# A change to a kernel

A Trainium2 kernel in raw Bass. Each change is traced through the code before it is run; then its result is given, and at the end why.

## The inputs

From the reference program:

~~~python
D_MODEL = 1024
BATCH = 1
SEQ = 256
DEPTH = 1
RET_WIDTH = D_MODEL
RET_HEADS = 8
RET_HEAD_DIM = RET_WIDTH // RET_HEADS
RET_CHUNK = 128
ROPE_BASE = 10000.0
LRU_WIDTH = D_MODEL
LRU_BLOCKS = 8
LRU_BLOCK_DIM = LRU_WIDTH // LRU_BLOCKS
LRU_C = 8.0
CONV_WIDTH = 4
MIX_WIDTH = RET_WIDTH + LRU_WIDTH
IN_SPLITS = (RET_WIDTH, 2 * RET_WIDTH, 3 * RET_WIDTH, 4 * RET_WIDTH, 4 * RET_WIDTH + LRU_WIDTH)
IN_WIDTH = 4 * RET_WIDTH + 2 * LRU_WIDTH
NORM_EPS = 1e-6
DEPTH_2 = 2
CTX_LEN = 256
GRID_W = 64
N_BRANCH = 3
BRANCH_W = D_MODEL // 2
HEAD_DIM = 64
ML_HEADS = 4
ML_HEAD_DIM = BRANCH_W // ML_HEADS
ML_CHUNK = 64
GQA_HEADS = BRANCH_W // HEAD_DIM
GQA_KV_HEADS = 2
GQA_GROUP = GQA_HEADS // GQA_KV_HEADS
NA_HEADS = BRANCH_W // HEAD_DIM
NA_WIN_R = 8
NA_WIN_C = 16
Q_BLOCK = 128
ROPE_THETA = 10000.0
FFN_DIM = ((8 * D_MODEL // 3 + 127) // 128) * 128
CONV_K = 3
EPS = 1e-6
IN_SPLITS_2 = tuple(sum(IN_SIZES[:i + 1]) for i in range(len(IN_SIZES) - 1))
def setup_inputs(seed=0):
    out = dict(first_inputs(seed))
    for name, value in second_inputs(seed + 1).items():
        if name != "x":
            out[name + "_2"] = value
    return out
def setup_inputs(seed=0):
    import zlib
    import numpy as np
    out = dict(_drawn_inputs(seed))
    spreads = {}
    factors = {'conv_b': 2.829,
     'gate_a_b': 34.225,
     'gate_x_b': 23.445,
     'g_post_ffn_2': 2.762,
     'g_ml_out_2': 3.097,
     'g_q_2': 8.0,
     'g_k_2': 8.0,
     'na_rpb_2': 25.557,
     'conv_b_2': 5.458}
    for name, (base, spread) in spreads.items():
        noise = np.random.default_rng([zlib.crc32(name.encode()), seed]).standard_normal(out[name].shape)
        drawn = base * np.exp(spread * noise) if base else spread * noise
        out[name] = jnp.asarray(drawn.astype(out[name].dtype))
    for name, factor in factors.items():
        out[name] = (out[name] * factor).astype(out[name].dtype)
    return out
~~~

## The kernel

This version passes the check below. Parts that the changes do not touch are left out, as marked.

~~~python
from contextlib import ExitStack
import numpy as np
import concourse.bass as bass
from concourse import mybir
F32 = mybir.dt.float32
F32R = mybir.dt.float32r
ACT = mybir.ActivationFunctionType
ALU = mybir.AluOpType
AX = mybir.AxisListType
P = 128
D = 1024
KD = D // P
T = 256
NT = T // P
TT = 2 * T
COLS = 512
# ... lines 17 to 22 left out
MOD_BLOCKS = 6 * D // P
# ... lines 24 to 28 left out
HEADS = 8
MH = 4
AH = 8
# ... lines 32 to 34 left out
FB = FF // P
# ... lines 36 to 52 left out
_TAB = [("ident", 128), ("causal", 128), ("anticausal", 128), ("rope_cos", 2 * HD),
        ("rope_sin", 2 * HD)]
TAT, NTAB = {}, 0
# ... lines 56 to 95 left out
USED_COLS = [KV_COLS if name == "w_in_2" and c == 0 else COLS for name, _, c, _ in stream()]
# ... lines 97 to 103 left out
    at = [8, 9, 10, 12, 15, 18, 21, 24, 27, 30, 34, 37, 40, 42, 43, 44]
# ... lines 105 to 124 left out
    before = (EARLY_MODS - slot + EARLY_SLOTS - 1) // EARLY_SLOTS
    return slot, before + n // MOD_SLOTS + 1, j - MOD_SLOTS if n >= MOD_SLOTS else slot + EARLY_SLOTS * (before - 1)
def build(nc, wst, mods_in, c_in, x_in, ctx_in, vec_in, tab_in, rot_in, decay_in, gatew_in, rowg_in, gout_in, bias_in, out, plan,
# ... lines 128 to 130 left out
    KB = 1024
    def sb(name, shape, at, dt=F32):
        return nc.alloc_sbuf_tensor_at(name, shape, dt, offset=base + int(at))
    resid = [sb("resid_c", [P, NT, D], 0), sb("resid_x", [P, NT, D], 8 * KB)]
    hT_hi = sb("hT_hi", [P, 2, KD, T], 16 * KB, F32R)
    hT_lo = sb("hT_lo", [P, 2, KD, T], 32 * KB, F32R)
    w_raw = sb("w_raw", [P, RING, KP * COLS], 48 * KB)
    w_hi = sb("w_hi", [P, RING, KP, COLS], 64 * KB, F32R)
    w_lo = sb("w_lo", [P, RING, KP, COLS], 80 * KB, F32R)
    up_hi = sb("up_hi", [P, KD, T], 16 * KB + UP_AT, F32R)
    up_lo = sb("up_lo", [P, KD, T], 32 * KB + UP_AT, F32R)
    R = 96 * KB
    C = R + 88.0625 * KB
    decay = sb("decay", [P, HEADS, T], 0)
    xT_hi = sb("xT_hi", [P, KD, T], 16 * KB, F32R)
    xT_lo = sb("xT_lo", [P, KD, T], 24 * KB, F32R)
    gatew = sb("gatew", [P, 2, HEADS, P], 32 * KB)
    xc = sb("xc", [P, HEADS, T], 40 * KB)
    mix_hi = sb("mix_hi", [P, 2 * KD, T], R, F32R)
    mix_lo = sb("mix_lo", [P, 2 * KD, T], R + 16 * KB, F32R)
    lru_r = sb("lru_r", [P, HEADS, T], R)
    lru_i = sb("lru_i", [P, HEADS, T], R + 16 * KB)
    qT = sb("qT", [P, HEADS, T], R + 32 * KB)
    kT = sb("kT", [P, HEADS, T], R + 40 * KB)
    v1 = sb("v1", [P, NT, D], R + 48 * KB)
    sg = sb("sg", [P, NT, D], R + 56 * KB)
    glT = sb("glT", [P, HEADS, T], R + 73 * KB)
    rot = sb("rot", [P, 2, T], R + 81 * KB)
    rot_tmp = sb("rot_tmp", [P, 2, T], R + 83 * KB)
    sT = sb("sT", [P, 2, 3 * P], R + 85 * KB)
# ... lines 161 to 166 stand in the diff
    o_mix = sb("o_mix", [P, 2 * NT, D], S)
    merged = sb("merged", [P, KD, TT], S)
    aq = sb("aq", [P, 2 * NT, BW], S)
    ak = sb("ak", [P, 2 * NT, P], S + 8 * KB)
# ... lines 171 to 189 left out
    junk_nv = sb("junk_nv", [P, D], R + 84.0625 * KB)
# ... lines 191 to 198 left out
    o_ffn = [sb("o_ffn_c", [P, NT, D], 24 * KB), sb("o_ffn_x", [P, NT, D], 40 * KB)]
    at = [C]
# ... lines 201 to 211 left out
    c_rows = small("c_rows", [P, 2, D])
    mod_w = small("mod_w", [P, MOD_SLOTS, D])
# ... lines 214 to 217 left out
    ss = small("ss", [P, 64])
    rs = small("rs", [P, 64])
    att = small("att", [P, 4, 4])
    eps = small("eps", [P, 1])
# ... lines 222 to 225 left out
    gain_mix = sb("gain_mix", [P, 2, D], R + 56.0625 * KB)
    gain_ffn = sb("gain_ffn", [P, 2, D], rows_at)
    junk_mix = sb("junk_mix", [P, 4, COLS], R + 16 * KB)
    nqT_lo = [sb(f"nqT_lo{j}", [P, TT], rows_at + (4 + 2 * j) * KB if j < 3 else R + 38 * KB, F32R) for j in range(4)]
    diag = sb("diag", [P, 2 * NT, P], rows_at + 8 * KB)
    conv = sb("conv", [P, 4, TT], rows_at)
    up_tok = sb("up_tok", [P, NT, COLS], R + 84 * KB)
    lam = sb("lam", [P, 4, HEADS], rows_at)
    bnst = sb("bnst", [P, 4, 8], rows_at + 128)
    onrm = sb("onrm", [P, 2, T], rows_at + 1 * KB)
    mod_w2 = sb("mod_w2", [P, D], rows_at + 4 * KB)
# ... lines 237 to 241 left out
    junk_gate, junk_ga = sb("junk_gate", [P, D], R + 48.0625 * KB), sb("junk_ga", [P, D], R + 56.0625 * KB)
    junk_mk = sb("junk_mk", [P, D], R + 24 * KB)
    ident = tab[:, TAT["ident"]:TAT["ident"] + P]
    def o_of(which, t):
        return o_mix[:, t, :] if which == "mix" else o_ffn[t // 2][:, t % 2, :]
# ... lines 247 to 274 left out
    def normed_pair(x, l, which, gi, p):
        of = groups(l, which)[gi]
        if l == LAYERS - 1 and which == "ffn":
            return (up_hi if x is hT_hi else up_lo)[:, 2 * p:2 * p + 2, (of[0] - NT) * P:(of[0] - NT + len(of)) * P]
        return x[:, of[0] // 2, 2 * p:2 * p + 2, of[0] % 2 * P:of[0] % 2 * P + len(of) * P]
# ... lines 280 to 288 stand in the diff
        return l == 0 and which == "ffn"
    def halved(l, which):
        return l > 0 or which == "ffn"
    def ntmp_pair(l, which, gi, p):
        w = len(groups(l, which)[gi]) * P
# ... lines 294 to 376 left out
    ctx_loaded = es.enter_context(nc.semaphore("ctx_loaded"))
# ... lines 378 to 388 left out
        def next(self, key):
            self.n += 1
            plan[(self.name, key)] = (self.name, self.n)
            return self.sem, 1
        def at(self, key):
            assert planning or (self.name, key) in plan, (self.name, key)
            name, n = plan.get((self.name, key), (self.name, 1))
            return by_name[name], n
# ... lines 397 to 467 left out
    root_ready = Counter("root_ready")
# ... lines 469 to 474 left out
    diag_ready = Counter("diag_ready")
    inv_ready = Counter("inv_ready")
    left_ready = Counter("left_ready")
    right_ready = Counter("right_ready")
# ... lines 479 to 521 left out
    def drained_at(key):
        b, n = plan.get(("bank", key), (0, 1))
        return bank_drained[b], n
    def ffn_lag(l):
        last = l == LAYERS - 1
# ... lines 527 to 541 left out
        def next(self):
            return self.tell(self.chain, self.chain.n)
        def tell(self, counter, key):
            inc = counter.next(key)
            self.at = counter.name, counter.n
            return inc
# ... lines 548 to 551 left out
        def last(self):
            return by_name[self.at[0]], self.at[1]
        def mark(self, counter, key):
            plan[(counter.name, key)] = self.at
    A, W = Steps("act_chain"), Steps("dve_chain")
    with nc.Block() as block:
        @block.sync
        def _(sp):
            sp.dma_start(resid[1][:, 1, :], x_in[:, 1, :]).then_inc(x_loaded[1], 16)
# ... lines 561 to 568 left out
            def load_gain(l, which):
# ... lines 570 to 574 left out
                for c in range(2 if l == 0 else 1):
                    row = gain_rows[gain_index(l, which), c, :, :].rearrange("k p -> (k p)").unsqueeze(0)
                    sp.dma_start(dst[:, 1 - c, :], row.to_broadcast([P, D])).then_inc(gain_loaded, 16)
# ... lines 578 to 611 left out
        def _(pe):
# ... lines 613 to 721 left out
            def ret_scores(h):
# ... lines 723 to 727 left out
                mm.then_inc(*filled(("rs", h)))
            def ret_out(h):
                pe.wait_ge(*drained_at(("rs", h)))
# ... lines 731 to 742 left out
            def norm_T(l, which, gi, pool="rot", pairs=range(KD // 2)):
                of = groups(l, which)[gi]
                if not by_rows(l, which):
                    for t in of:
                        pe.wait_ge(*diag_ready.at((l, which, t)))
                by_tile = which == "mix" and (gi == 1 or l == 0)
                if by_tile:
                    homes = [take(pe, ("nT", l, which, gi, p), pool) for p in range(KD // 2)]
                    for n, t in enumerate(of):
                        for p in range(KD // 2):
                            if p % 2 == 0:
                                pe.wait_ge(*(right_ready if p else left_ready).at((l, which, t)))
# ... lines 755 to 759 left out
                for p in () if by_tile else pairs:
                    if p % 2 == 0 and by_rows(l, which):
                        for t in of:
                            pe.wait_ge(*(right_ready if p else left_ready).at((l, which, t)))
# ... lines 764 to 830 left out
            def retention_early():
                for s in range(6):
                    if s < 4:
                        ret_scores(s)
                    if 1 <= s <= 4:
                        pe.wait_ge(*drained_at((("in", 4), 1)))
# ... lines 837 to 840 left out
            def retention_late():
# ... lines 842 to 844 left out
                pe.wait_ge(*drained_at((("in", 10), 1)))
# ... lines 846 to 866 left out
            def out_last():
                at = pieces[0]
                for t in range(NT):
                    for c in range(2):
                        key = (("out", c), t)
                        for p in range(2):
                            n = at + 2 * c + p
                            pieces[0] = max(pieces[0], n + 1)
                            if t == 0:
                                pe.wait_ge(hi_ready, n + 1)
                                pe.wait_ge(lo_ready, n + 1)
                                pe.wait_ge(*drained_at(("ry", 5 + KP * p)))
# ... lines 879 to 911 left out
            for c in range(2):
                if c == 1:
                    norm_T(0, "mix", 0, "ret")
                gemm_tok(("out", c), [0, 1], mix_hi, mix_lo, tiles=4, opens=False, closes=False,
                         inputs=None if c else lambda p: drained_at(("ry", KP * p + KP - 1)))
            out_last()
            for l in range(LAYERS):
# ... lines 919 to 951 left out
                def attention(kind, v_, prob):
                    if kind == "na":
                        pe.wait_ge(*drained_at((("nv", l), 3)))
                        pe.wait_ge(*drained_at((("nq", l), 4 // (512 // (TT - qs.start)) - 1)))
                    else:
                        pe.wait_ge(*drained_at(("gkT", l, 1)))
# ... lines 958 to 977 left out
                    def a_out(h, t):
                        heads = together(kind, l, t)
                        pe.wait_ge(*drained_at((kind, "t", l, h + heads - 1, t)))
# ... lines 981 to 1005 left out
                gemm_by_groups(first, l, "mix")
# ... lines 1007 to 1047 left out
                def ml_out(h, d):
                    if h == 0 and d == 0:
                        pe.wait_ge(*drained_at((("mv", l), 3)))
# ... lines 1051 to 1092 left out
                def turn_mlstm():
                    pe.wait_ge(*ml_y.at(l))
                    for h in range(MH):
                        ps = take(pe, ("my", l, h), "ret")
                        for t in q_tts:
                            mm = pe.transpose(ps[:, t * P:(t + 1) * P], ptmp[:, t, h * P:(h + 1) * P], ident)
# ... lines 1099 to 1111 left out
                def turn_up():
                    for t in q_tts:
                        pe.wait_ge(*drained_at((("upt", l), t)))
                    for g in range(2):
                        ps = take(pe, (("up", l, 0), g))
                        for j in range(2):
                            for n, t in enumerate(q_tts):
                                mm = pe.transpose(ps[:, (2 * j + n) * P:(2 * j + n + 1) * P],
                                                  up_tok[:, n, (2 * g + j) * P:(2 * g + j + 1) * P], ident)
                        mm.then_inc(*filled((("up", l, 0), g)))
                    yield
                if last:
                    gemm_by_groups([((("upt", l), t), "acc", [(slice(0, COLS), slice(0, COLS), slice(t * P, (t + 1) * P))], False)
# ... lines 1125 to 1138 left out
        def _(act):
            a = nc.scalar
            def split_hi(upto):
                while hi_done[0] < min(upto, NPIECES):
# ... lines 1143 to 1147 left out
                    a.activation(w_hi[:, p % RING, :, used], w_raw[:, p % RING, :].rearrange("p (k n) -> p k n", k=KP)[:, :, used],
                                 ACT.Copy).then_inc(hi_ready, 1)
# ... lines 1150 to 1152 left out
            act.dma_start(resid[1][:, 0, :], x_in[:, 0, :]).then_inc(x_loaded[0], 16)
            act.wait_ge(*eps_ready.at(0))
            a.activation(rs[:, 60:61], eps[:], ACT.Sqrt).then_inc(*A.next())
            act.wait_ge(x_loaded[0], 16)
            a.activation(xn1[:, 0, :], resid[1][:, 0, :], ACT.Square, accum_out=ss[:, 0:1]).then_inc(*A.next())
            act.wait_ge(*A.last())
            act.wait_ge(*square_ready.at(0))
            a.activation(rs[:, 0:2], ss[:, 0:2], ACT.Sqrt, scale=1.0 / D, bias=eps[:]).then_inc(*A.tell(root_ready, "b1"))
            act.wait_ge(*xn_inv.at(0))
            a.activation(xn1[:, 1, 0:COLS], resid[1][:, 1, 0:COLS], ACT.Copy, scale=rs[:, 3:4]).then_inc(*A.tell(xn_left, 0))
            act.wait_ge(vec_loaded, 16)
            for g in range(KD // 2):
# ... lines 1165 to 1167 left out
                for j in range(2):
                    k = 2 * g + j
                    a.activation(xT_hi[:, k, :], ps[:, j * T:(j + 1) * T], ACT.Copy, scale=V("norm_in_g", k))\
                        .then_inc(*(A.tell(xT_hi_ready, g) if j else A.next()))
            a.activation(lam[:, 0, :], V("lambda", 0, HEADS), ACT.Abs).then_inc(*A.next())
            act.wait_ge(*A.last())
            a.activation(lam[:, 1, :], lam[:, 0, :], ACT.Exp, scale=-1.0).then_inc(*A.next())
            act.wait_ge(*A.last())
            a.activation(lam[:, 2, :], lam[:, 1, :], ACT.Ln, bias=1.0).then_inc(*A.tell(lam_ready, 0))
            split_hi(RING + 2)
            def lru_in(c):
                for g in range(2):
# ... lines 1180 to 1182 left out
                    for j in range(2):
                        n = 4 * c + 2 * g + j
                        a.activation(xc[:, n, :], psum(key)[:, j * T:(j + 1) * T], ACT.Identity, scale=V("conv_w", 24 + n),
                                     bias=V("conv_b", n)).then_inc(*(A.tell(taps_begun, n // 2) if j else A.next()))
            def lru_gate(n):
# ... lines 1188 to 1190 left out
                a.activation(lru_r[:, n, :], psum(key)[:, 0:T], ACT.Sigmoid, bias=V("gate_a_b", n)).then_inc(*A.next())
                a.activation(lru_i[:, n, :], psum(key)[:, T:2 * T], ACT.Sigmoid, bias=V("gate_x_b", n)).then_inc(*A.drain(key))
            def swap(c, dst, i):
                for g in range(2):
# ... lines 1195 to 1199 left out
                    a.activation(dst[0:HD, b:b + 2, :], ps[HD:P, :, :], ACT.Copy).then_inc(*A.next())
                    a.activation(dst[HD:P, b:b + 2, :], ps[0:HD, :, :], ACT.Copy).then_inc(*A.tell(swapped, key))
# ... lines 1202 to 1209 left out
            def tok(c, dst, func):
                half = slice(0, COLS) if c < 6 else slice(COLS, D)
# ... lines 1212 to 1216 left out
            def ret_sqrt(h, split=True):
# ... lines 1218 to 1220 left out
                a.activation(bnst[:, h % 2, 6:8], att[:, 2 * (h % 2):2 * (h % 2) + 2, 1], ACT.Sqrt, bias=eps[:])\
                    .then_inc(*A.tell(ret_root, h))
            def ret_affine(h):
# ... lines 1224 to 1227 left out
                for t in range(NT):
                    a.activation(onrm[:, h % 2, t * P:(t + 1) * P], ps[:, t * P:(t + 1) * P], ACT.Identity,
                                 scale=bnst[:, 2 + h % 2, 2 + t:3 + t], bias=bnst[:, 2 + h % 2, 4 + t:5 + t])\
                        .then_inc(*(A.drain(key) if t == NT - 1 else A.next()))
                A.mark(ret_normed, h)
            def ret_scaled(h):
                act.wait_ge(*ret_inv.at(h))
                for t in range(NT):
                    o = onrm[:, h % 2, t * P:(t + 1) * P]
                    a.activation(o, o, ACT.Copy, scale=bnst[:, 2 + h % 2, 2 + t:3 + t])                        .then_inc(*(A.tell(ret_rows, h) if t == NT - 1 else A.next()))
            def ret_mix(h):
                ahead(("ry", h))
                act.wait_ge(*filled_at(("ry", h)))
                a.activation(mix_hi[:, h, :], psum(("ry", h))[:, 0:T], ACT.Copy).then_inc(*A.tell(ret_hi, h))
# ... lines 1242 to 1247 stand in the diff
            a.activation(c_rows[:], c_rows[:], ACT.Silu).then_inc(*A.tell(c_ready, 0))
            lru_in(1)
            swap(2, qT, 0)
            for n in range(4):
                lru_gate(n)
# ... lines 1253 to 1258 stand in the diff
                a.activation(lru_r[:, n, :], lru_r[:, n, :], ACT.Exp, scale=lam[:, 0, n:n + 1]).then_inc(*A.tell(lru_a, n))
                if n % 4 == 3:
                    split_hi(24 + n // 4)
            tok(4, v1, ACT.Copy)
            split_hi(26)
            act.wait_ge(*A.last())
            act.wait_ge(*lru_ix.at(HEADS - 1))
            a.activation(xc[:], lru_r[:], ACT.Square).then_inc(*A.tell(lru_e2, 0))
            a.activation(rs[:, 60:61], eps[:], ACT.Sqrt).then_inc(*A.next())
            split_hi(27)
            act.wait_ge(*lru_clamped.at(0))
            a.activation(xc[:], xc[:], ACT.Sqrt, bias=1.0).then_inc(*A.tell(lru_mult, 0))
            split_hi(28)
            tok(5, sg, ACT.Silu)
# ... lines 1273 to 1302 left out
            tok(10, v1, ACT.Copy)
            for n in range(4, HEADS):
                lru_mix(n)
            split_hi(49)
            ret_sqrt(4, False)
            split_hi(50)
            ret_affine(4)
            ret_sqrt(5, False)
# ... lines 1311 to 1341 stand in the diff
                act.wait_ge(*A.last())
                a.activation(rs[:, 56 + t:57 + t], ss[:, 56 + t:57 + t], ACT.Sqrt, scale=1.0 / D, bias=eps[:])\
                    .then_inc(*A.tell(root_ready, (l, which, t)))
            def norm_hi(l, which, gi, p):
                act.wait_ge(*hT_tmp_ready.at((l, which, gi, p)))
                if halved(l, which):
                    o = 0 if which == "mix" else 3
                    key, of = ("nT", l, which, gi, p), groups(l, which)[gi]
                    s = 1 - of[0] // 2
                    a.activation(ntmp_pair(l, which, gi, p)[:, 0, :], psum(key)[:, 0:len(of) * P], ACT.Identity,
                                 scale=scol[:, 2 * p, s:s + 1], bias=modT[:, l, 8 * o + 2 * p, s:s + 1]).then_inc(*A.drain(key))
# ... lines 1353 to 1360 stand in the diff
            norm_hi(0, "mix", 0, 1)
            split_hi(LAST_OUT + 4)
            for p in (2, 3):
                norm_hi(0, "mix", 0, p)
            def out_squares(t, c):
                cols = slice(c * COLS, (c + 1) * COLS)
                at = 8 + 4 * t + c
                act.wait_ge(*h1_ready.at((t, c)))
                a.activation(xn1[:, t, cols], resid[1][:, t, cols], ACT.Square, accum_out=ss[:, at:at + 1])\
                    .then_inc(*(A.tell(h1_squares, t) if c else A.next()))
                act.wait_ge(*u1_ready.at((t, c)))
                a.activation(sg[:, t, cols], u1[:, t, cols], ACT.Square, accum_out=ss[:, at + 2:at + 3])\
                    .then_inc(*(A.tell(u1_squares, t) if c else A.next()))
            def out_root(t):
                act.wait_ge(*u1_sum.at(t))
                a.activation(rs[:, 58 + t:59 + t], ss[:, 28 + t:29 + t], ACT.Sqrt, scale=1.0 / D, bias=eps2[:])\
                    .then_inc(*A.tell(root_ready, (0, "mix", 2 + t)))
            def resid_root(t):
                act.wait_ge(*h1_sum.at(t))
                a.activation(rs[:, t:t + 1], ss[:, 26 + t:27 + t], ACT.Sqrt, scale=1.0 / D, bias=eps[:])\
                    .then_inc(*A.tell(root_ready, ("b1out", t)))
# ... lines 1382 to 1385 left out
            norm_left(0, "mix", 2)
# ... lines 1387 to 1392 left out
            norm_left(0, "mix", 3)
# ... lines 1394 to 1397 left out
            def output(l, which, w, tts, nxt):
                for c in range(2):
                    for g, t in enumerate(tts):
# ... lines 1401 to 1412 left out
                        if c == 1 and g == 0:
                            a.activation(rs[:, 60:61], eps[:], ACT.Sqrt).then_inc(*A.next())
                        act.wait_ge(*filled_at(key))
                        if c == 0:
                            if which == "mix" and g == 0:
                                act.wait_ge(*merged_ready.at((l, KD - 1)))
                            a.activation(o[:, 0:COLS], psum(key)[:], ACT.Copy).then_inc(*A.next())
                        act.wait_ge(*A.last())
                        a.activation(junk, psum(key)[:], ACT.Square, accum_out=ss[:, 8 + 2 * t + c:9 + 2 * t + c])\
                            .then_inc(*(A.tell(stat_ready, (l, which, t)) if c else A.drain(key)))
                        if c:
                            act.wait_ge(*post_ms.at((l, which, t)))
                            act.wait_ge(*stat_ready.at((l, which, t)))
                            a.activation(rs[:, 4 + t:5 + t], ss[:, 9 + 2 * t:10 + 2 * t], ACT.Sqrt, scale=1.0 / D,
                                         bias=ss[:, 24 + t:25 + t]).then_inc(*A.tell(post_root, (l, which, t)))
                            if final and two:
                                split_hi(after + 3)
                                norm_hi(*nxt, 0, 2)
                                norm_left(*nxt, tts[-2])
                            elif final:
# ... lines 1433 to 1436 left out
                                if which == "ffn":
                                    norm_left(*nxt, tts[-2])
                            if nxt is not None:
# ... lines 1440 to 1448 left out
                                if by_rows(*nxt) and (not two or g < len(tts) - 2) and not (g == len(tts) - 2 and which == "ffn"):
                                    norm_left(*nxt, t)
                            if final:
                                if two:
                                    norm_left(*nxt, t)
# ... lines 1454 to 1461 left out
                            if nxt is None:
                                for half in range(2):
                                    cols = slice(half * COLS, (half + 1) * COLS)
                                    act.wait_ge(*resid_ready.at(("end", t, half)))
                                    act.dma_start(out[:, t - NT, cols], resid[1][:, t - NT, cols]).then_inc(out_stored, 16)
            for l in range(LAYERS):
# ... lines 1468 to 1482 left out
                def evac_T(key, dst, func=ACT.Copy, scale=1.0, nt=None, beside=None, halves=False):
                    nt = nt or nq
                    per = 512 // nt
                    def evacuate(g, key):
# ... lines 1487 to 1491 left out
                        a.activation(to, src, func, scale=scale)\
                            .then_inc(*(A.tell(qk_hi, key) if halves else A.drain(key)))
                    slots([(key, g) for g in range(4 // per)], evacuate, beside=beside)
                def evac_tok(key, ts, out_of, func=ACT.Copy, scale=1.0, beside=None):
                    def evacuate(g, key):
                        dst, src = out_of(ts[g], psum(key))
                        a.activation(dst, src, func, scale=scale).then_inc(*A.drain(key))
                    slots([(key, g) for g in range(len(ts))], evacuate, beside=beside)
                def attention(kind, y, prob):
                    def exponential(h, t):
# ... lines 1502 to 1510 left out
                        a.activation(prob[:, prob_of(h, t), 0:keys(t)], psum((kind, "s", l, h, t))[:, score_at(h, t)], ACT.Exp,
                                     bias=att[:, h % 4, 0:1], accum_out=ss[:, 32 + t % 2 * AH + h:33 + t % 2 * AH + h])\
# ... lines 1513 to 1543 left out
                    if kind == "na" and not last:
                        act.dma_start(resid[0][:], ctx_in).then_inc(ctx_loaded, 16)
# ... lines 1546 to 1553 left out
                for t in tts:
# ... lines 1555 to 1558 left out
                    a.activation(ak[:, t, :], ps[:, 0:P], ACT.Copy).then_inc(*A.tell(ak_raw, (l, t)))
                    a.activation(av[:, t, :], ps[:, P:2 * P], ACT.Copy).then_inc(*A.next())
# ... lines 1561 to 1566 left out
                for g, t in enumerate(q_tts):
# ... lines 1568 to 1570 left out
                    a.activation(aq[:, t, :], psum(key)[:], ACT.Copy).then_inc(*A.drain(key))
# ... lines 1572 to 1580 left out
                a.activation(rows[0:G, 3, :], rows[0:G, 2, :], ACT.Exp, scale=-1.0).then_inc(*A.next())
                split_hi(piece("w_in_2", l, 3))
                act.wait_ge(*A.last())
                a.activation(rows[0:G, 2, :], rows[0:G, 3, :], ACT.Ln, bias=1.0).then_inc(*A.tell(log_ready, l))
                split_hi(piece("w_in_2", l, 3) + 1)
                act.wait_ge(*qk_ss.at(l))
                a.activation(rs[:, 8:48], ss[:, 8:48], ACT.Sqrt).then_inc(*A.tell(qk_root, l))
                evac_T(("mq", l), mqT)
                def heads_hi():
                    for j in range(4):
# ... lines 1591 to 1593 left out
                        a.activation(gqT_hi[:, j, t0:TT], psum(key)[:, t0:TT], ACT.Copy).then_inc(*A.tell(qk_hi, key))
                        yield
                    for j in range(2):
# ... lines 1597 to 1599 left out
                        a.activation(gkT_hi[:, j, :], psum(key)[:], ACT.Copy).then_inc(*A.tell(qk_hi, key))
# ... lines 1601 to 1637 left out
                a.activation(rs[:, 8:24], ss[:, 8:24], ACT.Sqrt, scale=4.0).then_inc(*A.tell(ml_root, l))
# ... lines 1639 to 1647 left out
                def merge(b, beside=None):
                    per = 512 // nq
                    def gates(half):
                        def gate(g, key):
# ... lines 1652 to 1663 left out
                            a.activation(dst, psum(key)[:].rearrange("p (b t) -> p b t", b=per), ACT.Tanh, scale=0.5)\
# ... lines 1665 to 1670 left out
                    for half in range(2):
# ... lines 1672 to 1678 left out
                        if half == 1 and b < 2:
# ... lines 1680 to 1684 left out
                            for j in range(4):
                                a.activation(yT_hi[:, j, t0:TT], (y_ga, y_na)[b][:, j, t0:TT], ACT.Copy)\
                                    .then_inc(*A.tell(yT_hi_ready, (l, b + 1, j)))
                def merged_halves(half):
                    for k in range(4 * half, 4 * half + 4):
# ... lines 1690 to 1692 left out
                        a.activation(dst, unpaired(merged[:, k, t0:TT]), ACT.Copy, scale=0.5).then_inc(*A.tell(merged_hi, (l, k)))
# ... lines 1694 to 1700 left out
                if last:
                    for t in q_tts:
# ... lines 1703 to 1705 left out
                        a.activation(up_tok[:, t - NT, :], psum(key)[:], ACT.Copy).then_inc(*A.drain(key))
                for c in range(FB // 2 + lag):
                    if c < FB // 2:
                        for g in range(4 // per):
# ... lines 1710 to 1714 left out
                            for j in range(per):
# ... lines 1716 to 1720 left out
                                a.activation(to, src, ACT.Identity,
                                             scale=V(f"ffn_w{l}", 2 * FB + blk), bias=V(f"ffn_b{l}", blk))\
# ... lines 1723 to 1725 left out
                    if done >= 0:
# ... lines 1727 to 1732 left out
                        a.activation(fT_hi[:, 2 * done:2 * done + 2, t0:TT], conv[:, 0:2, conv_cols(done)], ACT.Copy)\
# ... lines 1734 to 1737 left out
        def _(dve):
# ... lines 1739 to 1753 left out
            v.memset(eps[:], EPS).then_inc(*W.tell(eps_ready, 0))
            dve.wait_ge(x_loaded[1], 16)
            v.scalar_tensor_tensor(xn1[:, 1, :], resid[1][:, 1, :], 1.0, resid[1][:, 1, :], ALU.mult, ALU.mult,
                                   accum_out=ss[:, 1:2]).then_inc(*W.tell(square_ready, 0))
            dve.wait_ge(*root_ready.at("b1"))
            v.reciprocal(rs[:, 2:4], rs[:, 0:2]).then_inc(*W.tell(xn_inv, 0))
            dve.wait_ge(*W.last())
            for half, t in ((0, 0), (1, 0), (1, 1)):
                cols = slice(half * COLS, (half + 1) * COLS)
                v.tensor_scalar(xn1[:, t, cols], resid[1][:, t, cols], rs[:, 2 + t:3 + t], None, ALU.mult)\
# ... lines 1764 to 1776 left out
            v.tensor_scalar(lam[:, 3, :], V("lambda", 0, HEADS), -1.0, 0.0, ALU.mult, ALU.max).then_inc(*W.next())
# ... lines 1778 to 1783 left out
            def modulations():
                for i, (m, sets) in enumerate(mod_jobs()):
# ... lines 1786 to 1791 left out
                    for s in sets:
                        w = mod_slot[slot]
                        product = w if s == sets[-1] else junk_of_mod(m)
                        mm = v.scalar_tensor_tensor(product, w, 1.0, c_rows[:, s, :], ALU.mult, ALU.mult,
                                                    accum_out=modT[:, l, j, s:s + 1])
# ... lines 1797 to 1806 left out
            def rotate(key, dst, b, rotated, tk):
                ahead(key)
                dve.wait_ge(*swapped.at(key))
                dve.wait_ge(rot_loaded, 16)
                ps = psum(key)[:].rearrange("p (b t) -> p b t", b=2)
                v.tensor_tensor(rot_tmp[:], ps, rot[:, 0, :].unsqueeze(1).to_broadcast([P, 2, T]), ALU.mult).then_inc(*W.drain(key))
                v.tensor_tensor(dst[:, b:b + 2, :], dst[:, b:b + 2, :], rot[:, 1, :].unsqueeze(1).to_broadcast([P, 2, T]), ALU.mult)\
                    .then_inc(*W.next())
# ... lines 1815 to 1820 stand in the diff
                dve.wait_ge(*taps_begun.at(i))
                for j in range(3):
                    if j:
                        dve.wait_ge(*W.last())
# ... lines 1825 to 1831 left out
            def ret_decay(h, more=0):
                key = ("rs", h)
# ... lines 1834 to 1855 left out
            def ret_shift(h):
                mu = att[:, 2 * (h % 2):2 * (h % 2) + 2, 0]
                dve.wait_ge(*ret_root.at(h))
                v.reciprocal(bnst[:, 2 + h % 2, 2:4], bnst[:, h % 2, 6:8]).then_inc(*W.next())
# ... lines 1860 to 1862 left out
            def ret_centred(h):
# ... lines 1864 to 1870 left out
                for t in range(NT):
                    v.scalar_tensor_tensor(onrm[:, h % 2, t * P:(t + 1) * P], ps[:, t * P:(t + 1) * P], mu[:, t:t + 1],
                                           sg[:, t, h * P:(h + 1) * P], ALU.subtract, ALU.mult)                        .then_inc(*(W.drain(key) if t == NT - 1 else W.next()))
            def ret_inverse(h):
                dve.wait_ge(*ret_root.at(h))
                v.reciprocal(bnst[:, 2 + h % 2, 2:4], bnst[:, h % 2, 6:8]).then_inc(*W.tell(ret_inv, h))
            def ret_gate(h):
                dve.wait_ge(*ret_normed.at(h))
                o = onrm[:, h % 2, :].rearrange("p (t c) -> p t c", t=NT)
                v.tensor_tensor(o, o, sg[:, :, h * P:(h + 1) * P], ALU.mult).then_inc(*W.tell(ret_y, h))
# ... lines 1881 to 1888 left out
            def lru_input(n):
                ahead(("gate", n))
                dve.wait_ge(*drained_at(("gate", n)))
                v.tensor_tensor(lru_i[:, n, :], lru_i[:, n, :], xc[:, n, :], ALU.mult).then_inc(*W.tell(lru_ix, n))
            def lru_gating(n):
                ahead((("in", 6 + n // 4), n % 4 // 2))
                dve.wait_ge(*drained_at((("in", 6 + n // 4), n % 4 // 2)))
                v.tensor_tensor(xc[:, n, :], xc[:, n, :], glT[:, n, :], ALU.mult).then_inc(*W.tell(lru_gated, n))
            def lru_lo(n):
                dve.wait_ge(*lru_hi.at(n))
                v.tensor_tensor(mix_lo[:, HEADS + n, :], xc[:, n, :], mix_hi[:, HEADS + n, :].bitcast(F32), ALU.subtract)\
# ... lines 1900 to 1928 left out
            for n in range(4, HEADS - 1):
                lru_input(n)
            mod_ops(2)
            lru_input(HEADS - 1)
# ... lines 1933 to 1955 left out
            for g in range(2):
                dve.wait_ge(*drained_at((("in", 5), g)))
# ... lines 1958 to 2002 left out
            for n in range(4, HEADS):
# ... lines 2004 to 2014 left out
            for n in range(4, HEADS):
# ... lines 2016 to 2021 left out
            for g in range(2):
                dve.wait_ge(*drained_at((("in", 11), g)))
# ... lines 2024 to 2032 left out
            ret_lo(4)
            split_lo(54)
            mod_ops(1)
            ret_var_of(7, -2)
# ... lines 2037 to 2042 stand in the diff
            mod_ops(2)
            ret_lo(6)
            split_lo(57)
            mod_ops(1)
# ... lines 2047 to 2057 left out
                    .then_inc(*W.next())
            def post_gains(l, which):
                o = 0 if which == "mix" else 3
                dve.wait_ge(*W.last())
                g_post = V(f"g_post_{which}{l}", 0, KD)
# ... lines 2063 to 2079 stand in the diff
                of = groups(l, which)[gi]
                dve.wait_ge(*filled_at(key))
                s = 1 - of[0] // 2
                tmp = ntmp_pair(l, which, gi, p)
# ... lines 2084 to 2103 left out
            def norm_second(l, which):
                for p in range(KD // 2):
                    norm_tmp(l, which, 1, p)
                    if p:
                        norm_lo(l, which, 1, p - 1)
# ... lines 2109 to 2116 stand in the diff
                split_lo(LAST_OUT + 1 + p)
                norm_lo(0, "mix", 0, p)
            split_lo(LAST_OUT + 3)
            norm_tmp(0, "mix", 0, 2)
# ... lines 2121 to 2124 left out
            def out_sum(t, c):
                key, cols = (("out", c), t), slice(c * COLS, (c + 1) * COLS)
                dve.wait_ge(*filled_at(key))
                r = resid[1][:, t, cols]
# ... lines 2129 to 2133 left out
                v.tensor_tensor(u1[:, t, cols], r, gout_row[:, cols], ALU.mult).then_inc(*W.tell(u1_ready, (t, c)))
            def first_sums(t):
                q = 8 + 4 * t
                dve.wait_ge(*h1_squares.at(t))
                v.scalar_tensor_tensor(ss[:, 24 + t:25 + t], ss[:, q:q + 1], ss[:, q + 1:q + 2], eps[:], ALU.add, ALU.mult)\
# ... lines 2139 to 2146 left out
            def resid_rows(t):
                dve.wait_ge(*root_ready.at(("b1out", t)))
                v.reciprocal(rs[:, 2 + t:3 + t], rs[:, t:t + 1]).then_inc(*W.next())
                dve.wait_ge(*W.last())
                v.tensor_scalar(resid[1][:, t, :], u1[:, t, :], rs[:, 2 + t:3 + t], None, ALU.mult).then_inc(*W.next())
# ... lines 2152 to 2155 left out
            norm_right(0, "mix", 2)
# ... lines 2157 to 2163 left out
            norm_right(0, "mix", 3)
# ... lines 2165 to 2169 left out
            def post(l, which, w, tts, gains, nxt):
# ... lines 2171 to 2180 left out
                for g, t in enumerate(tts):
                    ahead(((w, l, 0), g), g > 0 and which == "mix")
                    dve.wait_ge(*drained_at(((w, l, 0), g)))
                    o = o_of(which, t)
                    v.tensor_scalar(ss[:, 24 + t:25 + t], ss[:, 8 + 2 * t:9 + 2 * t], 1.0 / D, EPS, ALU.mult, ALU.add)\
                        .then_inc(*W.tell(post_ms, (l, which, t)))
                    v.tensor_tensor(o[:, 0:COLS], o[:, 0:COLS], gains[:, t // 2, 0:COLS], ALU.mult).then_inc(*W.next())
                for g, t in enumerate(tts):
# ... lines 2189 to 2208 left out
                    v.tensor_tensor(o[:, COLS:D], psum(key)[:], gains[:, t // 2, COLS:D], ALU.mult).then_inc(*W.drain(key))
                    if final and two:
                        norm_right(*nxt, tts[-2])
# ... lines 2212 to 2215 left out
                    v.reciprocal(ss[:, 28 + t:29 + t], rs[:, 4 + t:5 + t]).then_inc(*W.next())
# ... lines 2217 to 2220 left out
                    r = resid[t // 2][:, t % 2, :]
                    if l == 0 and which == "mix" and t < 2:
                        dve.wait_ge(ctx_loaded, 32)
                    if nxt is None:
                        for half in range(2):
                            cols = slice(half * COLS, (half + 1) * COLS)
# ... lines 2227 to 2236 left out
                    if nxt is not None:
# ... lines 2238 to 2247 left out
                        if not (two and g == len(tts) - 2):
                            norm_right(*nxt, t)
# ... lines 2250 to 2269 left out
            for l in range(LAYERS):
# ... lines 2271 to 2281 left out
                for g, t in enumerate(q_tts):
                    ahead((("aq", l), g))
                    dve.wait_ge(*drained_at((("aq", l), g)))
# ... lines 2285 to 2299 left out
                v.reciprocal(ss[:, 8:48], rs[:, 8:48]).then_inc(*W.next())
# ... lines 2301 to 2340 left out
                def attention(kind, prob):
# ... lines 2342 to 2354 left out
                    def scale(h, t):
                        dve.wait_ge(*exp_done.at((kind, l, h + 1, t)))
                        c = 32 + t % 2 * AH + h
                        v.reciprocal(rs[:, c:c + 2], ss[:, c:c + 2]).then_inc(*W.next())
                        dve.wait_ge(*W.last())
                        for i in range(2):
                            p_ = prob[:, prob_of(h + i, t), 0:keys(t)]
                            v.tensor_scalar(p_, p_, rs[:, c + i:c + i + 1], None, ALU.mult)                                .then_inc(*W.tell(scaled, (kind, l, h + i, t)))
# ... lines 2363 to 2500 left out
                def ml_norm(h, d):
                    for g in range(len(q_tts) // 2):
# ... lines 2503 to 2508 left out
                        v.tensor_copy(rs[:, 48:50], ps[:, :, P]).then_inc(*W.next())
# ... lines 2510 to 2516 left out
                        v.reciprocal(rs[:, 50:52], rs[:, 52:54]).then_inc(*W.next())
# ... lines 2518 to 2566 left out
                v.reciprocal(ss[:, 8:24], rs[:, 8:24]).then_inc(*W.next())
# ... lines 2568 to 2639 left out
                def branch(b, half, g, per):
# ... lines 2641 to 2644 left out
                    dve.wait_ge(*drained_at((("zg", l, b, half), g)))
# ... lines 2646 to 2835 left out
~~~

## The check

Each version is built for the chip and then run in the instruction-level simulator with its race detector on. The run must end, and the outputs must be finite and agree with the reference within bounds. A version can fail by a data race, a semaphore race, a deadlock, NaN or inf, wrong values, a read of memory that it has not written, or a refusal by the build. The simulator fills memory that was never written with NaN and refuses most reads of bytes that still belong to an earlier tile.

## Change 1, to the kernel above

~~~diff
--- before.py
+++ after.py
@@ -161,6 +161,8 @@
     xn1 = sb("xn1", [P, NT, D], R + 32 * KB)
     mod_w3 = sb("mod_w3", [P, D], R + 68 * KB)
     u1 = sb("u1", [P, NT, D], R + 73 * KB)
+    ctx_rows = sb("ctx_rows", [P, NT, D], 32 * KB)
+    ctx_scaled = sb("ctx_scaled", [P, NT, D], 24 * KB)
     gout_row = sb("gout_row", [P, D], R + 64 * KB)
     S = R
     ntmp_low = sb("ntmp_low", [P, 4, TT], S)
@@ -280,9 +282,13 @@
     def rows_of(l, which, t):
         if l:
             return o_ffn[t // 2][:, t % 2, :]
-        return sg[:, t % 2, :] if which == "mix" else o_mix[:, t, :]
+        if which == "mix":
+            return ctx_scaled[:, t, :] if t < NT else sg[:, t % 2, :]
+        return o_mix[:, t, :]
     def rows_from(l, which, t):
-        return u1[:, t - NT, :] if l == 0 and which == "mix" and t >= NT else resid[t // 2][:, t % 2, :]
+        if l == 0 and which == "mix":
+            return u1[:, t - NT, :] if t >= NT else ctx_rows[:, t, :]
+        return resid[t // 2][:, t % 2, :]
     def by_rows(l, which):
         return l == 0 or which == "mix"
     def shared(l, which):
@@ -1242,6 +1248,14 @@
             def lru_mix(n):
                 act.wait_ge(*lru_gated.at(n))
                 a.activation(mix_hi[:, HEADS + n, :], xc[:, n, :], ACT.Copy).then_inc(*A.tell(lru_hi, n))
+            def norm_left(l, which, t):
+                act.wait_ge(*A.last())
+                act.wait_ge(*inv_ready.at((l, which, t)))
+                a.activation(rows_of(l, which, t)[:, 0:COLS], rows_from(l, which, t)[:, 0:COLS], ACT.Copy, scale=ss[:, 4 + t:5 + t])\
+                    .then_inc(*A.tell(left_ready, (l, which, t)))
+            def ctx_square(t):
+                a.activation(ctx_scaled[:, t, :], ctx_rows[:, t, :], ACT.Square, accum_out=ss[:, 56 + t:57 + t]).then_inc(*A.next())
+                act.wait_ge(*A.last())
             lru_in(0)
             split_hi(2 * RING)
             act.wait_ge(c_loaded, 16)
@@ -1253,6 +1267,7 @@
             swap(3, kT, 0)
             for n in range(4, HEADS):
                 lru_gate(n)
+            act.dma_start(ctx_rows[:], ctx_in).then_inc(ctx_loaded, 16)
             act.wait_ge(*lam_scaled.at(0))
             act.wait_ge(*A.last())
             for n in range(HEADS):
@@ -1311,31 +1326,26 @@
             split_hi(51)
             tok(11, sg, ACT.Silu)
             ret_affine(5)
+            act.wait_ge(ctx_loaded, 16)
+            ctx_square(0)
             split_hi(53)
             ret_sqrt(6, False)
             ret_mix(4)
+            ctx_square(1)
+            for t in range(NT):
+                a.activation(rs[:, 56 + t:57 + t], ss[:, 56 + t:57 + t], ACT.Sqrt, scale=1.0 / D, bias=eps[:])\
+                    .then_inc(*A.tell(root_ready, (0, "mix", t)))
             split_hi(55)
             ret_scaled(6)
             ret_mix(5)
             ret_sqrt(7, False)
-            act.wait_ge(*drained_at(("rs", HEADS - 1)))
-            act.dma_start(resid[0][:], ctx_in).then_inc(ctx_loaded, 16)
             split_hi(56)
             ret_scaled(7)
+            for t in range(NT):
+                norm_left(0, "mix", t)
             ret_mix(6)
             ret_mix(7)
             split_hi(LAST_OUT)
-            act.wait_ge(ctx_loaded, 16)
-            for t in range(NT):
-                a.activation(sg[:, t, :], resid[0][:, t, :], ACT.Square, accum_out=ss[:, 56 + t:57 + t]).then_inc(*A.next())
-                act.wait_ge(*A.last())
-                a.activation(rs[:, 56 + t:57 + t], ss[:, 56 + t:57 + t], ACT.Sqrt, scale=1.0 / D, bias=eps[:])\
-                    .then_inc(*A.tell(root_ready, (0, "mix", t)))
-            def norm_left(l, which, t):
-                act.wait_ge(*A.last())
-                act.wait_ge(*inv_ready.at((l, which, t)))
-                a.activation(rows_of(l, which, t)[:, 0:COLS], rows_from(l, which, t)[:, 0:COLS], ACT.Copy, scale=ss[:, 4 + t:5 + t])\
-                    .then_inc(*A.tell(left_ready, (l, which, t)))
             def norm_root(l, which, t, junk):
                 act.wait_ge(*resid_ready.at((l, which, t)))
                 a.activation(junk, resid[t // 2][:, t % 2, :], ACT.Square, accum_out=ss[:, 56 + t:57 + t]).then_inc(*A.next())
@@ -1353,8 +1363,6 @@
                     act.wait_ge(*A.last())
                 a.activation(normed_pair(hT_hi, l, which, gi, p), ntmp_pair(l, which, gi, p), ACT.Copy)\
                     .then_inc(*A.tell(hT_hi_ready, (l, which, gi, p)))
-            for t in range(NT):
-                norm_left(0, "mix", t)
             split_hi(LAST_OUT + 2)
             norm_hi(0, "mix", 0, 0)
             split_hi(LAST_OUT + 3)
@@ -1815,6 +1823,17 @@
                 dve.wait_ge(*W.last())
                 v.tensor_tensor(dst[:, b:b + 2, :], dst[:, b:b + 2, :], rot_tmp[:], ALU.add).then_inc(*W.tell(rotated, tk))
                 dve.wait_ge(*W.last())
+            def norm_right(l, which, t):
+                dve.wait_ge(*root_ready.at((l, which, t)))
+                v.reciprocal(ss[:, 4 + t:5 + t], rs[:, 56 + t:57 + t])\
+                    .then_inc(*(W.tell(inv_ready, (l, which, t)) if by_rows(l, which) else W.next()))
+                dve.wait_ge(*W.last())
+                if not by_rows(l, which):
+                    v.tensor_scalar(diag[:, t, :], ident, ss[:, 4 + t:5 + t], None, ALU.mult)\
+                        .then_inc(*W.tell(diag_ready, (l, which, t)))
+                    return
+                v.tensor_scalar(rows_of(l, which, t)[:, COLS:D], rows_from(l, which, t)[:, COLS:D], ss[:, 4 + t:5 + t], None, ALU.mult)\
+                    .then_inc(*W.tell(right_ready, (l, which, t)))
             def conv_pair(i):
                 key = (("in", i // 2), i % 2)
                 ahead(key)
@@ -2037,6 +2056,8 @@
             ret_centred(7)
             ret_inverse(7)
             split_lo(55)
+            for t in range(NT):
+                norm_right(0, "mix", t)
             ret_lo(5)
             mod_ops(1)
             split_lo(56)
@@ -2063,17 +2084,6 @@
                 n, c0 = 2 if l == 0 else 1, gain_column(l, which)
                 v.tensor_tensor(gcol[:, :, c0:c0 + n], modT[:, l, 8 * (o + 2):8 * (o + 3), 0:n],
                                 g_post.unsqueeze(2).to_broadcast([P, KD, n]), ALU.mult).then_inc(*W.tell(gcol_ready, (l, which)))
-            def norm_right(l, which, t):
-                dve.wait_ge(*root_ready.at((l, which, t)))
-                v.reciprocal(ss[:, 4 + t:5 + t], rs[:, 56 + t:57 + t])\
-                    .then_inc(*(W.tell(inv_ready, (l, which, t)) if by_rows(l, which) else W.next()))
-                dve.wait_ge(*W.last())
-                if not by_rows(l, which):
-                    v.tensor_scalar(diag[:, t, :], ident, ss[:, 4 + t:5 + t], None, ALU.mult)\
-                        .then_inc(*W.tell(diag_ready, (l, which, t)))
-                    return
-                v.tensor_scalar(rows_of(l, which, t)[:, COLS:D], rows_from(l, which, t)[:, COLS:D], ss[:, 4 + t:5 + t], None, ALU.mult)\
-                    .then_inc(*W.tell(right_ready, (l, which, t)))
             def norm_tmp(l, which, gi, p):
                 o = 0 if which == "mix" else 3
                 key = ("nT", l, which, gi, p)
@@ -2109,8 +2119,6 @@
                 norm_lo(l, which, 1, KD // 2 - 1)
             v.memset(acol[:], 0.0).then_inc(*W.tell(gates_clear, 0))
             norm_gains(0, "mix")
-            for t in range(NT):
-                norm_right(0, "mix", t)
             split_lo(LAST_OUT)
             for p in range(2):
                 norm_tmp(0, "mix", 0, p)
~~~

### Trace

1. Inventory, in diff order.
   - Buffers: `ctx_rows` at 32 KB and `ctx_scaled` at 24 KB, each [P, 2, 1024] fp32, 8 KB per partition.
   - `rows_of` and `rows_from` now send (0, "mix", t<2) to those buffers instead of `sg` and `resid[0]`.
   - ACT: `norm_left` is defined earlier, and `ctx_square` is new (writes `ctx_scaled`, `ss[:, 56+t]`).
   - ACT: the context DMA moves to just after the gates and fills `ctx_rows`.
   - ACT: squares, roots and `norm_left` move into the retention tail. The late DMA, its `rs` wait and the old block go.
   - ACT: the second `norm_left` loop goes.
   - DVE: `norm_right` is defined earlier and called after `split_lo(55)`.
   - DVE: the old definition goes, and so does the call between `norm_gains(0, "mix")` and `split_lo(LAST_OUT)`.

2. Bytes under `ctx_rows`, 32 to 40 KB. `gatew` is [P, 2, 8, 128] fp32, 8 KB, at the same place. Can the DMA overwrite weights still being read? The DMA follows `lru_gate(7)`, whose activations read `psum(key)` for ("gate", 7); that PSUM exists only after the PE has read `gatew`. The fill wait itself is in lines left out. The Trainium skill states that matmuls complete in program order, so gate 7 covers the earlier ones. `xc` begins at 40 KB and is untouched.

3. Another tenant there is `hT_lo[:, 0]`, 32 to 40 KB, written by `norm_lo(0, "mix", 0, p)`. Could it destroy `ctx_rows` before it is read? `norm_left` and `norm_right` read it and increment `left_ready` and `right_ready`; `norm_T` waits for both before its transposes, and `norm_tmp` waits on `filled_at(key)` before any `norm_lo`. The reads are finished by then.

4. Bytes under `ctx_scaled`, 24 to 32 KB: `xT_lo`, read by the input products. `ctx_square(0)` follows `tok(11, sg, ACT.Silu)`, which evacuates the last numbered input column block (6144/512 = 12 blocks, 0 to 11), and `ret_affine(5)`. The PE is then past `xT_lo`, provided block 11 is last in the stream, whose definition is left out. The later tenant `hT_hi[:, 1]` belongs to group 1, whose transposes follow group 0's on the PE. That closes by PE order.

5. Semaphore `ctx_loaded`. The first DMA gives 16 and ACT waits `ctx_loaded, 16` before `ctx_square(0)`. The second DMA, still under `kind == "na" and not last`, refills `resid[0]` and brings it to 32, which `post` awaits with `ctx_loaded, 32`. ACT has passed the wait for 16 before issuing the second, so no increments mix. The deleted wait on `("rs", HEADS - 1)` guarded `decay` at offset 0. The second DMA is much later on ACT, past `ret_scaled(7)`, which waits `ret_inv.at(7)`, issued by DVE after its decay of head 7.

6. Statistics. `ctx_square(0)` accumulates into `ss[:, 56]`, `ctx_square(1)` into `ss[:, 57]`; each is followed by `act.wait_ge(*A.last())`. The two Sqrts then write `rs[:, 56]` and `rs[:, 57]` and tell `root_ready`. DVE waits for that, so it also sees the DMA's rows and the finished square before overwriting `ctx_scaled[:, t, 512:1024]`. ACT writes columns 0 to 511, DVE the rest: disjoint.

7. Can ACT and DVE block each other? ACT order: roots, `split_hi(55)`, `ret_scaled(6)`, `ret_mix(5)`, `ret_sqrt(7)`, `split_hi(56)`, `ret_scaled(7)`, `norm_left`. DVE order: `ret_centred(7)`, `ret_inverse(7)`, `split_lo(55)`, `norm_right(0)`, `norm_right(1)`, `ret_lo(5)`. `ret_inverse(7)` needs `ret_root(7)`, issued earlier by ACT; `ret_scaled(7)` needs `ret_inv(7)`, which precedes DVE's norms; `norm_left` needs `inv_ready`, which needs only the roots. No cycle.

8. `sg`: tiles 2 and 3 still use it. `out_squares` writes it, `u1_squares` and `root_ready` (0, "mix", 2+t) follow, and `norm_right(0, "mix", 2+t)` waits on that root. Nothing there depended on the context rows.

9. Removed DVE call and the waits that went with it. Before, the order was `norm_gains(0, "mix")`, then `norm_right(0)` and `norm_right(1)`, then `split_lo(LAST_OUT)`, then `norm_tmp(0, "mix", 0, 0)`. The old `norm_right` contained `dve.wait_ge(*W.last())` after its reciprocal, so every older DVE instruction, the gains among them, was complete. Its `right_ready` increment also led through the PE to `filled_at(("nT", 0, "mix", 0, p))`, a second path.

10. After the change, is there any wait between the gains and their use? `right_ready` now fires before `norm_gains`, so the fill wait in `norm_tmp` proves nothing about the gains. The code just ahead of `post_gains`, apparently the end of `norm_gains`, is `.then_inc(*W.next())` with no wait after it; `post_gains` has to open with its own `dve.wait_ge(*W.last())`. `split_lo(LAST_OUT)` follows ACT's `hi_ready`, and ACT's `split_hi(LAST_OUT)` waits for nothing from `norm_gains`.

11. Does `norm_tmp` use the gains? Its printed head is `dve.wait_ge(*filled_at(key))`, then `s`, then `tmp`. Its sibling in `norm_hi` uses `scale=scol[:, 2 * p, s:s + 1]` and `bias=modT[...]` for the halved layers; for (0, "mix") `halved` is false, so DVE must apply both to all of the pair. `scol` is what `norm_gains` would prepare. The arithmetic lines, 2084 onward, are left out, and so is the body of `norm_gains`; a further wait there cannot be excluded.

12. Does queue order on DVE suffice? The Trainium skill on VectorE says that the drain does not make a same-engine read-after-write safe: a [P,1] statistic used as the next op's scalar operand was read stale without a semaphore. It adds that one intervening op removed it on silicon, and `split_lo` may supply one. Yet no wait printed between the write and the read covers the write, and that missing edge is what a race detector would report.

13. Weighing. The memory reuse, the counts and the cross-engine cycle close. The open place is `scol`, written by `norm_gains(0, "mix")` and read by the first `norm_tmp` with the ordering wait moved ahead of the write. The likeliest first failure is an unordered same-engine write and read in SBUF. A pass would rest on a wait in the lines left out.

Verdict before the run: it fails with a data race (chance of passing: 45 in 100).

### Result

The version failed with a data race.

~~~text
RaceCondition: Single-core race (core 0)
READ(scol_124) without proper synchronization with prior op WRITE(scol_124) which is DVE instruction #282, but this READ is only synchronized with DVE instructions through #281.
Prior Instruction I-15557 : DVE TensorTensor wait:S[dve_chain]>=108 out=[dt.float32@scol_124_set:[[16, 128], [1, 16]]] in=[dt.float32@scol_124_set:[[16, 128], [1, 16]], dt.float32@vec_116_set+120:[[596, 128], [1, 8], [0, 2]]] op=AluOpType.mult  update:S[dve_chain]++1
Current Instruction I-15563 : DVE TensorScalarPtr wait:S[bank_filled4]>=8 out=[dt.float32@ptmp_93_set:[[2048, 128], [1, 256]]] in=[dt.float32@bank4_set:[[512, 128], [1, 256]], dt.float32@scol_124_set+1:[[16, 128], [1, 1]], dt.float32@modT_119_set+1:[[192, 128], [1, 1]]] op0=AluOpType.mult reverse0=False op1=AluOpType.add reverse1=False apply_transpose=False is_tensor_scalar_addr=False is_scalar_tensor_tensor=False is_tensor_tensor_scan=False negate_second_output=False  update:S[dve_chain]++1
Prior Instruction Traceback:
  File 
~~~

## Trying a fix

Steps 9 and 10 found it. DVE #282, the TensorTensor write of `scol_124`, lacks a wait before `norm_tmp`, which waits `bank_filled4` >= 8 and knows DVE only through #281. One `W.last()` wait after `norm_gains(0, "mix")` must supply it, for both early pairs.

~~~diff
--- before.py
+++ after.py
@@ -2120,4 +2120,5 @@
             v.memset(acol[:], 0.0).then_inc(*W.tell(gates_clear, 0))
             norm_gains(0, "mix")
+            dve.wait_ge(*W.last())
             split_lo(LAST_OUT)
             for p in range(2):
~~~

The wait names the last step that `norm_gains` issued, so DVE knows of the `scol` write before any `norm_tmp`. It adds no increment, so no planned count moves, and it waits only for older DVE work, so it closes no cycle. The remaining risk is a second fault that the first hid: a later reader or a reused buffer in left-out lines that also leaned on the moved `norm_right` or `norm_left`. The printed handovers look closed, so a pass is likely. Chance of passing: 87 in 100.

The patched version passed the check.

The pass confirms that the added wait closes the reported pair and that no second fault showed in the check; the patched version was not run on a chip. It is a cure: the moved context work stays early. The added order holds `split_lo(LAST_OUT)` until `norm_gains` has finished; a wait before the `norm_tmp` loop would serve too. That the wait names a step of `norm_gains` rests on its left-out body.

## Why change 1 failed

A DVE read of a scalar operand that an earlier DVE instruction wrote needs a wait that covers the write, or an explicit drain between them; the Trainium skill's VectorE page says the DRAIN after every DVE op is not enough. Before the change, `dve.wait_ge(*W.last())` inside the two `norm_right` calls gave it. That page also says one intervening DVE op removed the stale read, and `split_lo(LAST_OUT)` stands between, so harm on a chip is unclear.

The trace in hindsight. The forecast before the run was right. Steps 9 and 10 decided it, and both hold on this point. Step 10's "has to open with its own `dve.wait_ge(*W.last())`" concerns `post_gains`, which does not stand between `norm_gains` and `norm_tmp` in the printed calls. Step 11 inferred the `scol` read from `norm_hi`, with the `norm_tmp` arithmetic left out; the message confirms it. The failing run settles the doubt about a hidden wait: none covered the write. Step 3 says that `norm_T` waits for both signals before its transposes; the printed code waits for a tile's `right_ready` only before pairs 2 and 3. The first pairs of `hT_lo` lie over tile 0 of `ctx_rows`, so the reuse still holds. Steps 2 and 4 rested on left-out waits and stream order; the pass of the patched version closes them for the simulator.

To carry over. When moving a block earlier on one engine, list the waits inside it and the signals it sends, and check whether a later access on the same engine or another, here a same-engine read of a scalar operand, was ordered only by them.
